# A change to a kernel

A Trainium2 kernel in raw Bass. Each change is traced through the code before it is run; then its result is given, and at the end why.

## The inputs

From the reference program:

~~~python
D_MODEL = 1024
BATCH = 1
SEQ = 512
DEPTH = 1
DEC_BATCH = 8
DEC_SEQ = 8
PAST_LEN = 2048
PAGE_SIZE = 128
MIX_W = D_MODEL
ATT_W = MIX_W // 2
SGU_W = MIX_W - ATT_W
N_ATT_HEADS = 8
D_V = ATT_W // N_ATT_HEADS
D_QK = D_V // 2
N_SGU_GROUPS = 8
SGU_GC = SGU_W // N_SGU_GROUPS
CHUNK = 128
IN_W = 3 * ATT_W + 2 * SGU_W
N_EXPERT_GROUPS = 4
EXPERTS_PER_GROUP = 4
N_EXPERTS = N_EXPERT_GROUPS * EXPERTS_PER_GROUP
TOP_K_IN_GROUP = 2
D_EXPERT = D_MODEL // 2
Q_BLOCK = 128
KV_PAGES_PER_STEP = 8
EPS = 1e-6
kernel_name = "hymba_diffattn_sgu_hmoe_step"
F32 = jnp.float32
_drawn_inputs = setup_inputs
def setup_inputs(seed: int = 0) -> dict:
    key = jax.random.key(seed)
    ks = iter(jax.random.split(key, 48))
    def nrm(shape, scale):
        return jax.random.normal(next(ks), shape, F32) * scale
    n_pages = PAST_LEN // PAGE_SIZE
    n_pool = (5 * DEC_BATCH * n_pages) // 4
    page_table = jax.random.permutation(next(ks), n_pool)[:DEC_BATCH * n_pages].reshape(DEC_BATCH, n_pages).astype(jnp.int32)
    L = DEPTH
    return {
        "x_prompt": nrm((BATCH, SEQ, D_MODEL), 1.0),
        "x_sample": nrm((DEC_BATCH, DEC_SEQ, D_MODEL), 1.0),
        "cache_k": nrm((L, n_pool, PAGE_SIZE, N_ATT_HEADS, 2 * D_QK), 1.0),
        "cache_v": nrm((L, n_pool, PAGE_SIZE, N_ATT_HEADS, D_V), 1.0),
        "page_table": page_table,
        "c_prompt": nrm((BATCH, D_MODEL), 1.0),
        "c_sample": nrm((DEC_BATCH, D_MODEL), 1.0),
        "w_ada": nrm((L, D_MODEL, 6 * D_MODEL), 0.5 * D_MODEL ** -0.5),
        "b_ada": nrm((L, 6 * D_MODEL), 0.02),
        "g_pre_mix": 1.0 + nrm((L, D_MODEL), 0.05),
        "g_post_mix": 1.0 + nrm((L, D_MODEL), 0.05),
        "g_pre_ffn": 1.0 + nrm((L, D_MODEL), 0.05),
        "g_post_ffn": 1.0 + nrm((L, D_MODEL), 0.05),
        "w_in": nrm((L, D_MODEL, IN_W), D_MODEL ** -0.5),
        "lam_q1": nrm((L, D_QK), 0.1),
        "lam_k1": nrm((L, D_QK), 0.1),
        "lam_q2": nrm((L, D_QK), 0.1),
        "lam_k2": nrm((L, D_QK), 0.1),
        "g_subln": 1.0 + nrm((L, D_V), 0.05),
        "sgu_ln_g": 1.0 + nrm((L, SGU_W), 0.05),
        "sgu_ln_b": nrm((L, SGU_W), 0.02),
        "sgu_ws": nrm((L, N_SGU_GROUPS, CHUNK, CHUNK), CHUNK ** -0.5),
        "sgu_bs": 1.0 + nrm((L, N_SGU_GROUPS, CHUNK), 0.02),
        "w_out": nrm((L, MIX_W, D_MODEL), MIX_W ** -0.5),
        "w_rg": nrm((L, D_MODEL, N_EXPERT_GROUPS), D_MODEL ** -0.5),
        "b_rg": nrm((L, N_EXPERT_GROUPS), 0.01),
        "w_re": nrm((L, D_MODEL, N_EXPERTS), D_MODEL ** -0.5),
        "b_re": nrm((L, N_EXPERTS), 0.01),
        "w_gate": nrm((L, N_EXPERTS, D_MODEL, D_EXPERT), D_MODEL ** -0.5),
        "w_up": nrm((L, N_EXPERTS, D_MODEL, D_EXPERT), D_MODEL ** -0.5),
        "w_down": nrm((L, N_EXPERTS, D_EXPERT, D_MODEL), D_EXPERT ** -0.5),
    }
def setup_inputs(seed=0):
    import zlib
    import numpy as np
    out = dict(_drawn_inputs(seed))
    spreads = {}
    factors = {'g_post_ffn': 4.085,
     'lam_q1': 3.72,
     'lam_k1': 4.334,
     'lam_q2': 3.919,
     'lam_k2': 3.804,
     'sgu_bs': 4.377,
     'b_re': 7.126}
    for name, (base, spread) in spreads.items():
        noise = np.random.default_rng([zlib.crc32(name.encode()), seed]).standard_normal(out[name].shape)
        drawn = base * np.exp(spread * noise) if base else spread * noise
        out[name] = __import__('jax').numpy.asarray(drawn.astype(out[name].dtype))
    for name, factor in factors.items():
        out[name] = (out[name] * factor).astype(out[name].dtype)
    return out
~~~

## The kernel

This version passes the check below. Parts that the changes do not touch are left out, as marked.

~~~python
import math
from contextlib import ExitStack
import numpy as np
import concourse.bass as bass
from concourse import mybir
ALU = mybir.AluOpType
ACT = mybir.ActivationFunctionType
F32 = mybir.dt.float32
I32 = mybir.dt.int32
AX = mybir.AxisListType.X
P = 128
D = 1024
KC = D // P
SEQ = 512
SB, ST, NS = 8, 8, 64
TOK = SEQ + NS
NT = 5
# ... lines 18 to 20 left out
H, DV, DQK = 8, 64, 32
# ... lines 22 to 31 left out
HALF = P // 2
# ... lines 33 to 46 left out
def constant_table():
# ... lines 48 to 71 left out
    cols["half"] = np.full((P, H), -0.5)
# ... lines 73 to 87 left out
    at["index"] = at["row"][0], OVER
# ... lines 89 to 91 left out
class Layout:
    RING, X, HT, MP = 0, 6 * UNIT, 6 * UNIT + 5120, 6 * UNIT + 9728
    QKT, V, MIX, CST = MP + 4096, MP + 8704, MP + 11264, MP + 16384
    def __init__(self, sb, ps, where, ncst):
        self.sb, self.ps, self.where = sb, ps, where
# ... lines 97 to 99 left out
        self.hT = self.at(self.HT, KC * TOK).rearrange("p (k t) -> p k t", k=KC)
        self.qT = self.at(self.QKT, HP * TOK).rearrange("p (h t) -> p h t", h=HP)
        self.kT = self.at(self.QKT + HP * TOK, HP * TOK).rearrange("p (h t) -> p h t", h=HP)
        self.v = self.at(self.V, NT * 512).rearrange("p (t n) -> p t n", t=NT)
        self.mix = self.at(self.MIX, NT * D).rearrange("p (t n) -> p t n", t=NT)
        self.n_small = 0
    def at(self, off, n, p0=0, p1=P):
        return self.sb[p0:p1, off:off + n]
    def cst(self, name, p1=P):
        off, n = self.where[name]
        return self.at(self.CST + off, n, 0, p1)
    def take(self, n):
        off = self.small + self.n_small
        self.n_small += n
        return off
def chain(eng, sem, count):
    def link(ins):
        count[0] += 1
        ins.then_inc(sem, 1)
        eng.wait_ge(sem, count[0])
    link.count, link.sem = count, sem
    return link
ADA = [[0, 1, 2, 3], [1, 2, 3, 4], [1, 2, 3, 4]]
WIN = [4, 5, 0, 5, 2]
WIN_ORDER = ["k", "s", "u", "v", "q"]
# ... lines 125 to 130 stand in the diff
W_OUT = [2, 3]
EXPERT = [4, 5, 0, 1, 2, 3, 6, 7]
STATIC = [("ada", 0, j, s) for j, s in enumerate(ADA[0])] + [("win", 0, c, s) for c, s in enumerate(WIN[:3])] + \
         [("ada", r, j, s) for r in (1, 2) for j, s in enumerate(ADA[r])] + \
         [("win", 0, 3 + c, s) for c, s in enumerate(WIN[3:])]
ATTEND_SLOT = 3
ADA_SEQS = 9
def fills(kind, r, j):
    n = STATIC.index(next(u for u in STATIC if u[:3] == (kind, r, j)))
    return sum(u[3] == STATIC[n][3] for u in STATIC[:n + 1])
STATIC_USES = [sum(u[3] == s for u in STATIC) for s in range(8)]
def expert_slot(e, kind):
# ... lines 143 to 153 stand in the diff
class Program:
    def __init__(self, nc, a, o, where, ncst, ctx):
        self.spent, self.gathered, self.left = [], [], {}
        self.nc, self.a, self.o, self.ctx, self.ncst = nc, a, o, ctx, ncst
        sb = ctx.enter_context(nc.sbuf_tensor("sb", [P, Layout.CST + ncst + 528], F32))
        self.PS = ctx.enter_context(nc.psum_tensor("ps", [P, 8, 512], F32))
        self.L = Layout(sb, self.PS, where, ncst)
        L = self.L
        self.ints = ctx.enter_context(nc.sbuf_tensor("ints", [P, 112], I32))
        self.ck, self.cv = (a[n].rearrange("l n (j r) h d -> (l n j) (r h d)", r=ROWKEYS)
                            for n in ("cache_k", "cache_v"))
        self.dve_chain, self.pool_chain = self.lasting("dve_chain"), self.lasting("pool_chain")
        self.dve_count, self.pool_count = [0], [0]
        self.ring_full = [self.lasting(f"ring_full{s}") for s in range(8)]
        self.pages_full = [self.lasting(f"pages_full{s}") for s in range(6)]
        self.cst_in = self.lasting("cst_in")
        self.table_in = self.lasting("table_in")
        self.apart = self.lasting("apart")
        self.ada_done, self.mod_sb, self.mod_out, self.pages_in = (
            self.lasting(n) for n in ("ada_done", "mod_sb", "mod_out", "pages_in"))
        self.staged = self.lasting("staged")
        self.mod_outs = self.lasting("mod_outs")
        self.mod = nc.dram_tensor("mod_rows", (NS + 1, 6 * D), F32).ap()
        self.h2 = nc.dram_tensor("h2_rows", (TOK, D), F32).ap()
# ... lines 178 to 200 left out
    def up(self, sem, value):
        return value + self.left.get(id(sem), 0)
# ... lines 203 to 206 left out
    def condition(self, block):
        nc, a, L, PS = self.nc, self.a, self.L, self.PS
# ... lines 209 to 231 left out
        scale, shift = (L.at(c0 + 72 * i, 72).rearrange("p (k c) -> p k c", k=KC) for i in range(2))
# ... lines 233 to 235 left out
        half = self.stats[:, 44:45]
# ... lines 237 to 260 left out
        def _(pool):
            pool.memset(self.cS, 0.0).then_inc(zeroed, 1)
            pool.memset(half, -0.5).then_inc(half_set, 1)
            link = chain(pool, pchain, self.pool_count)
            pool.wait_ge(half_set, 1)
            for t in range(NT):
# ... lines 267 to 270 left out
                pool.tensor_tensor(self.rstd[0:n, t:t + 1], self.rstd[0:n, t:t + 1], half[0:n], ALU.pow
# ... lines 272 to 278 left out
        def _(act):
# ... lines 280 to 283 left out
            def evac(t):
                n = rows(t)
                act.wait_ge(tr_done, t + 1)
                act.activation(L.hT[:, 0:4, t * P:t * P + n],
                               PS[:, 2 * (t % 2), :].rearrange("p (k t) -> p k t", k=4)[:, :, 0:n],
                               ACT.Copy).then_inc(ev_a, 1)
# ... lines 290 to 300 left out
            for j in range(4):
                src = a["b_ada"].rearrange("a (r j n) -> a j r n", r=3, j=4)[:, j]
                for r in range(1, 3):
                    act.dma_start(self.bada[32 * j:32 * j + ADA_SEQS, r, :],
                                  src[0, r].partition_broadcast(ADA_SEQS)).then_inc(self.g_in, 16)
        @block.vector
        def _(dve):
# ... lines 308 to 334 left out
            link(dve.tensor_tensor(out4(scale), cols[:, 2:4, :, 0:ADA_SEQS], col4(g_pre), ALU.mult))
            dve.tensor_tensor(out4(shift), cols[:, 0:2, :, 0:ADA_SEQS], col4(b_sh), ALU.add).then_inc(cols_ready, 1)
            link(dve.tensor_tensor(out4(scale), out4(scale), col4(b_sc), ALU.add))
# ... lines 338 to 340 left out
            for k in range(KC):
                h = L.hT[:, k, 0:SEQ]
                dve.tensor_scalar(h, h, scale[:, k, 0:1], shift[:, k, 0:1], ALU.mult, ALU.add).then_inc(self.h_ready, 1)
            hs = L.hT[:, :, SEQ:TOK].rearrange("p k (b t) -> p k b t", b=SB)
            by_seq = lambda x: x[:, :, 1:ADA_SEQS].unsqueeze(3).to_broadcast([P, KC, SB, ST])
            link(dve.tensor_tensor(hs, hs, by_seq(scale), ALU.mult))
# ... lines 347 to 379 left out
        PS, L = self.PS, self.L
# ... lines 381 to 383 left out
        PS, L = self.PS, self.L
# ... lines 385 to 390 left out
    def spatial_weights_pe(self, pe):
        PS, L = self.PS, self.L
        pe.wait_ge(self.cst_in, 16)
        pe.wait_ge(self.ws_masked, 1)
        pe.wait_ge(self.post_ev, NT)
# ... lines 396 to 399 left out
        PS, L = self.PS, self.L
# ... lines 401 to 405 left out
    def load_unit(self, sp, unit):
        kind, r, j, slot = unit
        if kind == "ada":
            src = self.a["w_ada"][0].rearrange("(k p) n -> p k n", p=P)[:, 2 * j:2 * j + 2, 2048 * r:2048 * (r + 1)]
            dst = self.L.ring[slot].rearrange("p (k n) -> p k n", k=2)
        else:
            col = 512 * WIN_COL[WIN_ORDER[j]]
            src = self.a["w_in"][0, :, col:col + 512].rearrange("(k p) n -> p k n", p=P)
            dst = self.L.ring[slot].rearrange("p (k n) -> p k n", k=KC)
        sp.dma_start(dst, src).then_inc(self.ring_full[slot], 16)
    def ada_round(self, pe, r):
        bank, n = 7, ADA_SEQS if r else 32
        if r:
            pe.wait_ge(self.mod_sb, 4 * r - 3)
        for u, s in enumerate(ADA[r]):
            pe.wait_ge(self.ring_full[s], 16 * fills("ada", r, u))
            w = self.L.ring[s].rearrange("p (k n) -> p k n", k=2)
            for k in range(2):
                for j in range(4):
                    ins = pe.matmul(self.PS[32 * j:32 * j + n, bank, :], self.cS[:, 2 * u + k, 0:n],
# ... lines 426 to 444 left out
    def project(self, block):
        nc, a, o, L, PS = self.nc, self.a, self.o, self.L, self.PS
        grp_done, evac_done, post_done, post_ev = (self.sem(n) for n in ("grp_done", "evac_done", "post_done",
# ... lines 448 to 453 left out
        self.grp_done, self.evac_done, self.post_done, self.post_ev = grp_done, evac_done, post_done, post_ev
        self.u_done = u_done
        summed = self.summed = self.sem("summed")
        half = self.half = L.mix[0:NS, 3, 0:512]
# ... lines 458 to 460 left out
        E = self.E = [L.at(L.X + 512 * i, 512) for i in range(4)]
# ... lines 462 to 467 left out
        s0 = NT * WIN_ORDER.index("s")
# ... lines 469 to 474 left out
        def _(sp):
            for u in STATIC[6:]:
                before = [x for x in STATIC[:STATIC.index(u)] if x[3] == u[3]][-1]
                if before[0] == "win":
                    sp.wait_ge(grp_done, NT * (before[2] + 1))
# ... lines 480 to 486 left out
        def _(pool):
# ... lines 488 to 498 left out
            for t in range(NT):
# ... lines 500 to 502 left out
                pool.tensor_tensor(self.stats[0:n, 11:12], self.stats[0:n, 10:11], L.cst("half", n)[:, 0:1],
                                   ALU.pow).then_inc(rs_done, 1)
            pool.wait_ge(vs_ready, 4)
            pool.dma_start(o["sgu_prompt"][0, 0], E[(s0 + 3) % 4]).then_inc(vs_out, 16)
            pool.wait_ge(vs_ready, 5)
            pool.dma_start(o["sgu_sample"][0].rearrange("b t n -> (b t) n"), E[(s0 + 4) % 4][0:NS]).then_inc(vs_out, 16)
        @block.scalar
        def _(act):
            for n, (c, t) in enumerate(groups):
                r = rows(t)
                act.wait_ge(grp_done, n + 1)
                if t == 4:
                    act.wait_ge(summed, n // NT + 1)
                src = PS[0:r, n % 4, :]
                if n >= 4:
                    cb, tb = groups[n - 4]
                    if cb in "sk":
                        act.wait_ge(post_done, posts_to(n - 4))
# ... lines 521 to 526 left out
                if c in "su":
                    act.activation(E[n % 4][0:r], src, ACT.Gelu_apprx_tanh).then_inc(evac_done, 1)
                else:
                    act.activation(E[n % 4][0:r], src, ACT.Copy).then_inc(evac_done, 1)
                    act.wait_ge(evac_done, n + 1)
                    act.dma_start(k_o[t], E[n % 4][0:r]).then_inc(k_outs[n % 4], 16)
# ... lines 533 to 535 left out
        def _(dve):
            link = chain(dve, dchain, self.dve_count)
            def post(m):
                c, t = groups[m]
                r, i = rows(t), posts_to(m) - 1
                dve.wait_ge(post_done, i + 1)
                if c == "s" and t == 4:
                    dve.wait_ge(self.w8_made, 2)
                bank = PS[:, 4 + i % 2, :]
                if c == "s":
                    bias = self.bsT if t < 4 else self.bs8
                    dve.tensor_tensor(L.mix[0:r, t, 512:].rearrange("p (g n) -> p g n", g=H),
                                      bank[0:r].rearrange("p (g n) -> p g n", g=H),
                                      bias[0:r].unsqueeze(2).to_broadcast([r, H, 64]), ALU.add).then_inc(post_ev, 1)
                else:
                    dve.tensor_copy(L.kT[:, :, t * P:t * P + r],
                                    bank.rearrange("p (h t) -> p h t", h=HP)[:, :, 0:r]).then_inc(post_ev, 1)
            for n, (c, t) in enumerate(groups):
                r = rows(t)
                e = E[n % 4][0:r]
                if t == 4:
                    dve.wait_ge(grp_done, n + 1)
                    link(dve.tensor_copy(half, PS[NS:P, n % 4, :]))
                    dve.tensor_tensor(PS[0:NS, n % 4, :], PS[0:NS, n % 4, :], half, ALU.add).then_inc(summed, 1)
                if c == "s":
# ... lines 561 to 563 left out
                    dve.wait_ge(evac_done, n + 1)
# ... lines 565 to 570 left out
                elif c == "u":
                    if t == 0:
                        post(n - 1)
                        dve.wait_ge(post_ev, posts_to(n - 1))
                    dve.wait_ge(evac_done, n + 1)
                    dve.tensor_tensor(L.mix[0:r, t, 512:], e, L.mix[0:r, t, 512:], ALU.mult).then_inc(u_done, 1)
                if (c, t) == ("u", 2):
# ... lines 578 to 586 left out
                    for j in range(2):
                        last = dve.tensor_tensor_reduce(out=L.mix[:, j, 0:32], in0=lam[:, 64 * j:64 * j + 32],
                                                        in1=lam[:, 64 * j + 32:64 * j + 64], scale=1.0, scalar=0.0,
# ... lines 590 to 592 left out
                if (c, t) in ADA_AFTER:
                    if ADA_AFTER.index((c, t)) == 0:
                        dve.wait_ge(self.g_in, 16 * 8)
                    self.mod_evac(dve, ADA_AFTER.index((c, t)) + 1)
# ... lines 597 to 603 left out
        def _(pe):
            def post(m):
                c, t = groups[m]
                r, i = rows(t), posts_to(m) - 1
                if i >= 2:
                    pe.wait_ge(post_ev, i - 1)
                bank = PS[:, 4 + i % 2, :]
                if c == "s":
# ... lines 612 to 614 left out
                    for g in range(H):
                        w = self.wmT[:, g, :] if t < 4 else self.w8[:, g, :, :]
                        w = w.rearrange("p b t -> p (b t)") if t == 4 else w
                        for c in COLS[:-(-r // 64)]:
                            last = pe.matmul(bank[c:c + 64, 64 * g:64 * g + 64], w[:, c:c + 64],
                                             E[m % 4][0:r, 64 * g:64 * g + 64], start=True, stop=True)
                else:
                    pe.wait_ge(evac_done, m + 1)
                    for h in range(HP):
                        last = pe.transpose(bank[:, P * h:P * h + r], E[m % 4][0:r, P * h:P * h + P],
                                            L.cst("ident", r)[:, 0:r])
                last.then_inc(post_done, 1)
            for n, (c, t) in enumerate(groups):
# ... lines 628 to 633 left out
                if n >= 4:
                    pe.wait_ge(evac_done, n - 3)
# ... lines 636 to 647 left out
                last.then_inc(grp_done, 1)
# ... lines 649 to 656 left out
                if (c, t) in ADA_AFTER:
                    self.ada_round(pe, ADA_AFTER.index((c, t)) + 1)
    def load_pages(self, pool, cache, b, half, slot, k):
        index = self.ints[:, 80 + slot:81 + slot]
        pool.tensor_copy(index, self.ints[:, bass.ds(64 + 2 * b + half, 1)]).then_inc(self.staged, 1)
        pool.wait_ge(self.staged, k + 1)
        self.stand_apart(pool)
        pool.indirect_dma_start(self.L.ring[slot], None, cache,
                                bass.IndirectOffsetOnAxis(ap=index, axis=0)).then_inc(self.pages_full[slot], 16)
# ... lines 666 to 673 left out
    def power(self, pool, link, ss, n, r, scale, done):
        link(pool.tensor_scalar(ss[0:r], ss[0:r], scale, EPS, ALU.mult, ALU.add))
        pool.tensor_tensor(ss[0:r], ss[0:r], self.L.cst("half", r)[:, 0:n], ALU.pow).then_inc(done, 1)
    def attend_prompt(self, block):
        nc, a, o, L, PS = self.nc, self.a, self.o, self.L, self.PS
        (s_done, s_read, exp_done, a_ready, t_done, at_done, pv_done, o_read, ss_ready, ss_power) = (
            self.sem("c_" + n) for n in ("scores", "scores_read", "exp", "weights", "transposed", "evacuated",
                                         "pv", "o_read", "ss_ready", "ss_power"))
        dchain, pchain, zeroed = self.dve_chain, self.pool_chain, self.sem("c_zeroed")
        squared, v_out, lam_exp = self.sem("c_squared"), self.sem("v_out"), self.sem("lam_exp")
        self.mix_done, self.past_in, self.k_tr = self.sem("c_mix_done"), self.sem("d_past_in"), self.sem("d_k_tr")
        self.sample = dict(kt_act=self.sem("d_kt_act"), kt_dve=self.sem("d_kt_dve"))
        self.v_out = v_out
        self.setup, self.s_read_c, self.o_read_c = self.sem("d_setup"), s_read, o_read
        grp_done, evac_done, post_done, post_ev = self.grp_done, self.evac_done, self.post_done, self.post_ev
        n0 = L.X + 2048
        osb, sq = L.at(n0, 512), L.at(n0 + 512, 512)
        nm, sums, cf, r1 = (L.at(n0 + 1024 + 64 * i, 64) for i in range(4))
        slot = L.ring[ATTEND_SLOT]
        pb = [[slot[:, 1024 * i + 512 * j:1024 * i + 512 * j + 512] for j in range(2)] for i in range(3)]
        at = [slot[:, 3072 + 512 * i:3584 + 512 * i].rearrange("p (b q) -> p b q", b=4) for i in range(2)]
        ss = self.stats[:, 16:24]
        lam = self.lam
        work = [(i, h) for i in range(4) for h in range(H)]
        N = len(work)
        E = self.E
# ... lines 700 to 713 stand in the diff
            sp.wait_ge(self.mod_out, 16 * 2)
            sp.wait_ge(self.mod_outs, 16 * 8)
        @block.gpsimd
        def _(pool):
            link = chain(pool, pchain, self.pool_count)
            pool.wait_ge(self.lam_sum, 1)
            pool.wait_ge(grp_done, 3 * NT)
            self.load_pages(pool, self.ck, 0, 0, K_SLOT[0][0], 0)
            pool.wait_ge(self.ada_done, 3)
            self.load_pages(pool, self.ck, 0, 1, K_SLOT[0][1], 1)
            self.load_pages(pool, self.cv, 0, 0, V_SLOT[0], 2)
            link(pool.memset(L.mix[:, 4, 0:512], 0.0))
            unused = self.y_rows[FIXED * P:(LAST[0] + 1) * P].rearrange("(i q p) n -> p i q n", i=WIDE - 1, p=HALF)
            for c in range(2):
                cols = slice(512 * c, 512 * c + 512)
                pool.dma_start(unused[:, :, 3, cols], L.mix[0:HALF, 4:5, 0:512].to_broadcast([HALF, WIDE - 1, 512])
# ... lines 730 to 741 stand in the diff
            self.power(pool, link, ss, H, P, 1.0 / DV, ss_power)
            pool.wait_ge(zeroed, 64)
        @block.scalar
        def _(act):
            def project(c, t):
                r, src = rows(t), PS[0:rows(t), bank_of(c, t), :]
                act.wait_ge(grp_done, group_at(c, t) + 1)
# ... lines 749 to 759 stand in the diff
                    act.activation(L.v[0:r, t, :], src, ACT.Copy).then_inc(evac_done, 1)
# ... lines 761 to 768 stand in the diff
                    for j in range(2):
                        q = 2 * n + j
                        act.wait_ge(s_read, q + 1)
                        act.activation(pb[n % 3][j][:, 0:w], pb[n % 3][j][:, 0:w], ACT.Exp, bias=nm[:, q:q + 1],
                                       scale=-1.0, accum_out=sums[:, q:q + 1]).then_inc(exp_done, 1)
                if n >= 2:
                    m = n - 2
                    i, h = work[m]
                    act.wait_ge(t_done, m + 1)
                    if m >= 2:
                        act.wait_ge(pv_done, m - 1)
                    act.activation(at[m % 2][:, 0:i + 1, :],
                                   PS[:, 4 + m % 2, 0:P * (i + 1)].rearrange("p (b q) -> p b q", q=P),
                                   ACT.Copy).then_inc(at_done, 1)
                for c, t, part in beside(n):
                    if c != "turn" and part == 3:
                        project(c, t)
                if n == N - 3:
                    act.wait_ge(post_done, 3 * NT)
                    act.dma_start(L.at(L.X, PAST), a["past_bias"]).then_inc(self.past_in, 16)
        @block.vector
        def _(dve):
# ... lines 791 to 803 stand in the diff
                dve.wait_ge(exp_done, 2 * m + 2)
                link(dve.reciprocal(cf[:, q:q + 1], sums[:, q + 1:q + 2]))
                link(dve.scalar_tensor_tensor(cf[:, q:q + 1], sums[:, q:q + 1], lam[:, 133:134], cf[:, q:q + 1],
                                              ALU.mult, ALU.mult))
                dve.scalar_tensor_tensor(p1, p2, cf[:, q:q + 1], p1, ALU.mult, ALU.add).then_inc(a_ready, 1)
            heads = osb.rearrange("p (h d) -> p h d", h=H)
            def taken(i):
                dve.wait_ge(pv_done, H * (i + 1))
                l1 = sums[:, 16 * i:16 * i + 16].rearrange("p (h j) -> p h j", j=2)[:, :, 0]
                link(dve.reciprocal(r1[:, 0:H], l1))
                dve.tensor_tensor(heads, PS[:, 6, :].rearrange("p (h d) -> p h d", h=H),
                                  r1[:, 0:H].unsqueeze(2).to_broadcast([P, H, DV]), ALU.mult).then_inc(o_read, 1)
            def squares(i):
                dve.wait_ge(o_read, i + 1)
                dve.tensor_tensor(sq, osb, osb, ALU.mult).then_inc(squared, 1)
                dve.wait_ge(squared, i + 1)
                dve.tensor_reduce(ss, sq.rearrange("p (h d) -> p h d", h=H), AX, ALU.add).then_inc(ss_ready, 1)
            def normed(i):
                dve.wait_ge(ss_power, i + 1)
                link(dve.tensor_tensor(heads, heads, ss.unsqueeze(2).to_broadcast([P, H, DV]), ALU.mult))
                dve.tensor_tensor(L.mix[:, i, 0:512].rearrange("p (h d) -> p h d", h=H), heads,
                                  self.gsub.unsqueeze(1).to_broadcast([P, H, DV]), ALU.mult).then_inc(self.mix_done, 1)
                dve.wait_ge(self.mix_done, i + 1)
            dve.wait_ge(self.mod_sb, 9)
            dve.wait_ge(self.ada_done, 3)
            dve.wait_ge(lam_exp, 1)
# ... lines 830 to 835 stand in the diff
                    w, q = P * (i + 1), 2 * n
                    if n >= 3:
                        dve.wait_ge(t_done, n - 2)
                    for j in range(2):
                        dve.wait_ge(s_done, 2 * n + j + 1)
                        dve.tensor_tensor_reduce(out=pb[n % 3][j][:, 0:w], in0=PS[:, 2 * (n % 2) + j, 0:w],
                                                 in1=self.dist_bias[:, h, 384 - P * i:512], scale=-1.0, scalar=3e38,
                                                 op0=ALU.add, op1=ALU.min,
                                                 accum_out=nm[:, q + j:q + j + 1]).then_inc(s_read, 1)
                if n >= 1:
                    weights(n - 1)
# ... lines 847 to 854 stand in the diff
                    if n % H == 3:
                        squares(n // H - 1)
                    if n % H == 4:
                        normed(n // H - 1)
            taken(3)
            squares(3)
            dve.wait_ge(s_read, 2 * N)
            self.place_queries(dve)
            normed(3)
        @block.tensor
        def _(pe):
            def product(c, t, part):
                number = WIN_ORDER.index(c)
                w = L.ring[WIN[number]].rearrange("p (k n) -> p k n", k=KC)
                bank = bank_of(c, t)
# ... lines 870 to 878 stand in the diff
                        last = pe.matmul(PS[:, bank, :], L.hT[:, k, t * P:t * P + P], w[:, k, :],
                                         start=k == 0, stop=k == KC - 1)
                else:
                    for c0, k in ((0, part), (NS, part + KC // 2)):
                        last = pe.matmul(PS[c0:c0 + NS, bank, :], L.hT[:, k, SEQ:TOK], w[:, k, :],
                                         start=part == 0, stop=part == KC // 2 - 1)
                if part == 3:
                    last.then_inc(grp_done, 1)
# ... lines 887 to 902 stand in the diff
                    if n == 0:
                        pe.wait_ge(evac_done, 3 * NT)
# ... lines 905 to 911 stand in the diff
                                  L.kT[r:r + 32, h // 2, 0:P * (i + 1)], start=True, stop=True).then_inc(s_done, 1)
                if 2 <= n < N + 2:
                    m = n - 2
# ... lines 915 to 920 stand in the diff
                    last.then_inc(t_done, 1)
                if n == N:
                    pe.wait_ge(s_read, 2 * N)
                    self.turn_keys(pe, 0, 0, 0)
                for c, t, part in beside(n):
                    if c == "turn":
                        turn(t)
                    else:
                        product(c, t, part)
                if n >= 3:
                    m = n - 3
                    i, h = work[m]
                    pe.wait_ge(at_done, m + 1)
                    if h == 0:
                        pe.wait_ge(evac_done, group_at("v", i) + 1)
                        if i:
                            pe.wait_ge(o_read, i)
                    for c in COLS:
                        for b in range(i + 1):
                            last = pe.matmul(PS[c:c + 64, 6, DV * h:DV * h + DV],
                                             at[m % 2][:, b, c:c + 64],
                                             L.v[:, b, DV * h:DV * h + DV], start=b == 0, stop=b == i)
                    last.then_inc(pv_done, 1)
    def place_queries(self, dve):
# ... lines 945 to 955 left out
    def turn_keys(self, pe, b, ch, par):
        slot = K_SLOT[par][ch // 2]
# ... lines 958 to 969 left out
    def attend_sample(self, block):
        nc, a, L, PS = self.nc, self.a, self.L, self.PS
# ... lines 972 to 979 left out
        self.sample.update(s_read=s_read, pt=pt_done, pv=pv_done, at_act=at_act,
                           at_dve=at_dve, o_lo=o_lo, o_ready=o_ready, o_out=o_out)
# ... lines 982 to 984 left out
        S = [L.at(n0 + 2048 + 2112 * i, 2112) for i in range(2)]
# ... lines 986 to 1013 left out
        def _(pool):
            def refill(b, par, k, count):
                if k:
                    for half in range(2):
                        pool.wait_ge(k_tr, 16 * b + 8 * half + 8)
                        self.load_pages(pool, self.ck, b + 2, half, K_SLOT[par][half], count + half)
                if differs(b, 0):
                    for half in range(2):
                        if half == 0:
                            pool.wait_ge(pv_done, b)
                        if differs(b, SB) and differs(b, SB - 1):
                            self.load_pages(pool, self.cv, b, half, V_SLOT[half], count + (2 if k else 0) + half)
                    if not differs(b, SB - 2):
                        pool.wait_ge(k_tr, 16 * (SB - 1))
                        for half in range(2):
                            self.load_pages(pool, self.cv, SB - 1, half, LAST_V_SLOT[half], count + 2 + half)
# ... lines 1030 to 1044 left out
        def _(act):
            def evac(b, ch):
                for h in range(2):
# ... lines 1048 to 1050 left out
                    elif differs(b, 0):
                        act.wait_ge(s_done, 5 * b - 2 + ch)
                    act.activation(kt[ch % 2][:, h, :], PS[:, h, :], ACT.Copy).then_inc(kt_act, 1)
            def summed(f):
                act.wait_ge(pv_done, f + 1)
                act.activation(osb, PS[NS:P, 7, 0:256], ACT.Copy).then_inc(o_hi, 1)
            def step(b, par, keys, vals):
# ... lines 1058 to 1060 left out
                if not isinstance(b, int) or b >= 2:
                    summed(b - 2)
# ... lines 1063 to 1065 left out
                if vals:
# ... lines 1067 to 1069 left out
                    act.activation(at[:, 0:8, :], PS[:, 6, :].rearrange("p (g n) -> p g n", g=8),
                                   ACT.Copy).then_inc(at_act, 1)
                if keys:
                    evac(b, 3)
                if vals:
                    act.wait_ge(pt_done, 3 * f + 3)
                    act.activation(at[0:NS, 16, :], PS[0:NS, 6, 0:NS], ACT.Copy).then_inc(at_act, 1)
# ... lines 1077 to 1082 left out
        def _(dve):
            dve.wait_ge(self.setup, HP + 1)
            def evac(b, ch):
                for h in (2, 3):
# ... lines 1087 to 1089 left out
                    elif differs(b, 0):
                        dve.wait_ge(s_done, 5 * b - 2 + ch)
                    dve.tensor_copy(kt[ch % 2][:, h, :], PS[:, h, :]).then_inc(kt_dve, 1)
            def bias_max(b, ch, par):
# ... lines 1094 to 1096 left out
                dve.tensor_tensor_reduce(out=S[par][:, 512 * ch:512 * ch + n],
                                         in0=PS[:, 4 + (par + ch) % 2, 0:n],
                                         in1=past[:, 512 * ch:512 * ch + n] if ch < 4 else own,
                                         scale=1.0, scalar=-3e38, op0=ALU.add, op1=ALU.max,
# ... lines 1101 to 1104 left out
            def summed(f, par):
                dve.wait_ge(o_hi, f + 1)
                dve.wait_ge(pv_done, f + 1)
                dve.tensor_tensor(osum.rearrange("p g d -> p (g d)"), PS[0:NS, 7, 0:256], osb,
                                  ALU.add).then_inc(o_lo, 1)
                dve.wait_ge(o_lo, f + 1)
                dve.tensor_tensor(osum, osum, L.cst("diag", NS).unsqueeze(2).to_broadcast([NS, 4, DV]),
                                  ALU.mult).then_inc(o_own, 1)
                dve.wait_ge(o_own, f + 1)
                if not isinstance(f, int) or f >= 2:
                    dve.wait_ge(o_out[par], 8 * (f - par))
                dve.tensor_reduce(om[par], osum.rearrange("p g d -> p d g"), AX, ALU.add
                                  ).then_inc(o_ready, 1)
            def step(b, par, keys, vals):
# ... lines 1119 to 1121 left out
                if not isinstance(b, int) or b >= 2:
                    summed(b - 2, par)
# ... lines 1124 to 1161 left out
        def _(pe):
            def scores(b, ch, par):
                bank = PS[:, 4 + (par + ch) % 2, :]
# ... lines 1165 to 1169 left out
                for h in range(HP):
                    rhs = kt[ch % 2][:, h, :] if ch < 4 else L.kT[:, h, SEQ:TOK]
                    last = pe.matmul(bank[32 * h:32 * h + 32, 0:512 if ch < 4 else NS], qst[par][:, h, :], rhs,
                                     start=True, stop=True)
                last.then_inc(s_done, 1)
            def weights(f, part, par):
                if part:
                    pe.wait_ge(at_act if part == 1 else at_dve, 2 * f + 1 if part == 1 else f + 1)
# ... lines 1178 to 1183 left out
                if part < 2:
                    for g in range(8):
                        page = 8 * part + g
# ... lines 1187 to 1193 left out
            def values(f):
# ... lines 1195 to 1199 left out
                for half in range(2):
                    slot = V_SLOT[half] if differs(f, SB - 1) else LAST_V_SLOT[half]
                    pe.wait_ge(self.pages_full[slot], 16 + 16 * f if differs(f, SB - 1) else 8 * SB + 16)
                    vp = L.ring[slot].rearrange("p (g n) -> p g n", g=NPAGE // 2)
                    for g in range(NPAGE // 2):
                        page = half * 8 + g
# ... lines 1206 to 1238 left out
            pe.wait_ge(self.evac_done, 5 * NT)
            pe.wait_ge(self.post_ev, 3 * NT)
# ... lines 1241 to 1247 left out
    def merge(self, block):
        nc, a, L, PS = self.nc, self.a, self.L, self.PS
# ... lines 1250 to 1298 left out
        self.slotf, self.chosen, self.part = slotf, take("chosen", 10), take("part", 10)
# ... lines 1300 to 1307 left out
        halves, summed = self.sem("e_halves"), self.sem("e_summed")
        half = L.at(L.V + 2048, 512, 0, NS)
# ... lines 1310 to 1344 left out
        def _(act):
            def evac_mix(i):
# ... lines 1347 to 1350 left out
                act.activation(mixT[i % 2][:, 0:4, 0:n],
                               PS[:, 0, :].rearrange("p (k t) -> p k t", k=4)[:, :, 0:n], ACT.Copy).then_inc(ev_a, 1)
            def evac_h2(i):
# ... lines 1354 to 1357 left out
                act.activation(h2T[i % 2][:, 0:4, 0:m],
                               PS[:, 5, :].rearrange("p (k t) -> p k t", k=4)[:, :, 0:m], ACT.Copy).then_inc(h2_ev, 1)
# ... lines 1360 to 1380 left out
            for i, t in enumerate(ORDER):
# ... lines 1382 to 1384 left out
                else:
                    act.wait_ge(summed, 2)
# ... lines 1387 to 1405 left out
        def _(dve):
# ... lines 1407 to 1436 left out
            for i, t in enumerate(ORDER):
# ... lines 1438 to 1441 left out
                if t == 4:
                    for f, c in enumerate((i % 2, 1 - i % 2)):
                        bank = proj_bank(i, c)
                        dve.wait_ge(halves, f + 1)
                        link(dve.tensor_copy(half, PS[NS:P, bank, :]))
                        dve.tensor_tensor(PS[0:NS, bank, :], PS[0:NS, bank, :], half, ALU.add).then_inc(summed, 1)
                        dve.wait_ge(summed, f + 1)
# ... lines 1449 to 1570 left out
            link(dve.tensor_tensor(ob, ovpre.unsqueeze(1).to_broadcast([P, OVER, NE]),
                                   L.cst("index").unsqueeze(2).to_broadcast([P, OVER, NE]), ALU.is_le))
# ... lines 1573 to 1672 left out
    def scale(self, act, t):
# ... lines 1674 to 1676 left out
        act.activation(y, y, ACT.Copy, scale=self.weights[0:n, t, 0:1]).then_inc(self.scaled, 1)
# ... lines 1678 to 1683 left out
    def experts(self, block):
        nc, L, PS = self.nc, self.L, self.PS
        x_tr, xt_d = self.x_tr, self.xt_d
        (xt_a, g_done, u_done, sg_done, h_done, h_tr, ht_ev, d_done, y_a, y_d, ix_done) = (
            self.later(n) for n in ("xt_a", "gate", "up", "silu", "h", "h_tr", "ht_ev", "down",
                                         "y_a", "y_d", "index"))
# ... lines 1690 to 1705 left out
        def bank(b, n):
# ... lines 1707 to 1764 left out
        def _(act):
            def evac_x(e, par, n):
                act.wait_ge(x_tr, self.up(x_tr, e + 1))
                act.activation(tile_of("xT", par, KC, n)[:, 0:4, :], bank(2, n), ACT.Copy).then_inc(xt_a, 1)
            evac_x(0, 0, P)
            for e in range(MAIN + 1):
# ... lines 1771 to 1781 left out
                if e >= 1:
# ... lines 1783 to 1785 left out
                    act.activation(result(e - 1)[:, 0:512], PS[0:before, 5, :], ACT.Copy).then_inc(y_a, 1)
                if here:
                    act.wait_ge(h_tr, self.up(h_tr, e + 1))
                    act.activation(tile_of("hT", par, FC, n), bank(4, n), ACT.Copy).then_inc(ht_ev, 1)
                if e == MAIN - 1:
                    self.scale(act, 0)
            for t in range(1, EARLY):
                self.scale(act, t)
        @block.vector
        def _(dve):
            link = chain(dve, self.dve_chain, self.dve_count)
            sl = self.slotf.rearrange("p t j -> p (t j)")
            chosen, part = self.chosen, self.part
            ga, g = self.ga[0:2], self.ga[2]
            def choose():
                w = self.weights.rearrange("p t j -> p (t j)")
                for x, wx in zip(LAST, (chosen, part)):
                    link(dve.tensor_tensor(wx, self.G[:, :, x], self.G[:, :, x + 1], ALU.subtract))
                    link(dve.tensor_tensor(wx, wx, w, ALU.mult))
                for t in range(NT):
                    for i, wx in enumerate((chosen, part)):
# ... lines 1807 to 1809 left out
                for t in range(NT):
                    for i, wx in enumerate((chosen, part)):
                        half = selT[:, t, HALF * i:HALF * i + HALF]
                        last = dve.scalar_tensor_tensor(half, self.R[:, 2 * t + 1, 0:HALF], wx[:, 2 * t + 1:2 * t + 2],
                                                        half, ALU.mult, ALU.add)
                last.then_inc(sel_made, 1)
            def rows_to_gather():
                link(dve.tensor_scalar(part, sl, float(P * LAST[0]), None, ALU.is_ge))
                link(dve.scalar_tensor_tensor(part, sl, float(P * LAST[0] + P), part, ALU.is_lt, ALU.mult))
                link(dve.scalar_tensor_tensor(part, sl, float(P * LAST[1]), part, ALU.is_ge, ALU.add))
                link(dve.scalar_tensor_tensor(part, sl, -float(ZERO_ROW), part, ALU.add, ALU.mult))
                link(dve.tensor_tensor(self.ints[:, 32:42], sl, part, ALU.subtract))
# ... lines 1822 to 1959 left out
    def later_tiles(self, block):
        nc, L, PS = self.nc, self.L, self.PS
        (ix, xg_in, x_tr, xt, gate, silu, h_done, h_tr, ht, down, y_ready, y_out, up, self.added) = (
            self.later(n, n == "xg_in") for n in ("index", "xg_in", "x_tr", "xt", "gate", "silu", "h", "h_tr", "ht", "down",
# ... lines 1964 to 1998 left out
        def _(pool):
            def tile(j):
                index = self.ints[:, 60:61]
                pool.tensor_copy(index, self.ints[:, bass.ds(j + MAIN, 1)]).then_inc(ix, 1)
                pool.wait_ge(ix, self.up(ix, j + 1))
                self.stand_apart(pool)
                pool.indirect_dma_start(xg, None, self.h2,
                                        bass.IndirectOffsetOnAxis(ap=index, axis=0)).then_inc(xg_in, 16)
# ... lines 2007 to 2021 left out
        def _(act):
            def tile(j):
                act.wait_ge(x_tr, self.up(x_tr, j + 1))
                act.activation(xT[:, 0:512], PS[:, 2, :], ACT.Copy).then_inc(xt, 1)
# ... lines 2026 to 2028 left out
                act.activation(hT, PS[:, 4, :], ACT.Copy).then_inc(ht, 1)
                act.wait_ge(down, self.up(down, j + 1))
                act.activation(y[:, 0:512], PS[:, 5, :], ACT.Copy).then_inc(y_ready, 1)
# ... lines 2032 to 2087 left out
    def combine(self, block):
        a, o, L, PS = self.a, self.o, self.L, self.PS
# ... lines 2090 to 2096 left out
        def _(pe):
            for t in range(NT):
# ... lines 2099 to 2108 left out
                elif t % 2 == 0:
# ... lines 2110 to 2127 left out
        def _(act):
            for t in range(NT):
                n = rows(t)
                if t == 1:
                    self.scale(act, EARLY)
# ... lines 2133 to 2172 left out
OUTS = {"y_prompt": (1, SEQ, D), "y_sample": (SB, ST, D), "k_prompt": (1, 1, SEQ, H, 2 * DQK),
        "v_prompt": (1, 1, SEQ, H, DV), "sgu_prompt": (1, 1, P, 512), "k_sample": (1, SB, ST, H, 2 * DQK),
        "v_sample": (1, SB, ST, H, DV), "sgu_sample": (1, SB, ST, 512)}
def build(nc, a, o):
    where, table, _ = constant_table()
    with ExitStack() as ctx:
        p = Program(nc, a, o, where, table.shape[1], ctx)
        with nc.Block() as block:
            p.condition(block)
            p.project(block)
# ... lines 2183 to 2201 left out
~~~

## The check

Each version is built for the chip and then run in the instruction-level simulator with its race detector on. The run must end, and the outputs must be finite and agree with the reference within bounds. A version can fail by a data race, a semaphore race, a deadlock, NaN or inf, wrong values, a read of memory that it has not written, or a refusal by the build. The simulator fills memory that was never written with NaN and refuses most reads of bytes that still belong to an earlier tile.

## Change 1, to the kernel above

~~~diff
--- before.py
+++ after.py
@@ -125,6 +125,7 @@
 WIN_COL = {"q": 0, "k": 1, "v": 2, "u": 3, "s": 4}
 ADA_AFTER = [("s", 2), ("u", 1)]
 BESIDE = WIN_ORDER[3:]
+BESIDE_TILES = [0, 4, 1, 2, 3]
 K_SLOT = [[0, 1], [2, 3]]
 V_SLOT = [4, 5]
 LAST_V_SLOT = K_SLOT[0]
@@ -143,11 +144,13 @@
     q = 3 * e + kind
     slot = EXPERT[q % 8]
     return slot, STATIC_USES[slot] + (slot in W_OUT) + q // 8 + 1
+def turn_at(t):
+    return BESIDE_TILES.index(t)
 def group_at(c, t):
-    return 3 * NT + len(BESIDE) * t + (c == "v")
+    return 3 * NT + len(BESIDE) * turn_at(t) + (c == "v")
 def beside(n):
     t, k = n // H + 1, n % H
-    if n >= 4 * H:
+    if t > 3:
         return []
     return [[("q", t, 0), ("q", t, 1)], [("q", t, 2)], [("q", t, 3)], [("turn", t, 0)],
             [("v", t, 0)], [("v", t, 1)], [("v", t, 2)], [("v", t, 3)]][k]
@@ -700,14 +703,14 @@
         v_o = [o["v_prompt"][0, 0, t * P:(t + 1) * P].rearrange("t h d -> t (h d)") for t in range(4)] + \
             [o["v_sample"][0].rearrange("b t h d -> (b t) (h d)")]
         def bank_of(c, t):
-            return 6 if (c, t) == ("v", 0) else 7
+            return {("v", 0): 6, ("q", 4): 5, ("v", 4): 4}.get((c, t), 7)
         self.spent += [(s_done, 2 * N), (exp_done, 2 * N), (a_ready, N), (t_done, N), (at_done, N), (pv_done, N),
                        (ss_ready, 4), (ss_power, 4), (squared, 4), (v_out, 16 * NT), (lam_exp, 1),
                        (self.lam_sum, 1), (self.summed, NT), (grp_done, 5 * NT), (post_done, 3 * NT)]
         self.gathered += [(zeroed, 64), (self.table_in, 64), (self.pages_in, 16 * NPAGE // 2)]
         @block.sync
         def _(sp):
-            for t in range(NT):
+            for t in BESIDE_TILES:
                 sp.wait_ge(evac_done, group_at("v", t) + 1)
                 sp.dma_start(v_o[t], L.v[0:rows(t), t, :]).then_inc(v_out, 16)
             sp.wait_ge(v_out, 16 * NT)
@@ -730,12 +733,13 @@
                                ).then_inc(zeroed, 16)
                 pool.dma_start(unused[:, WIDE - 2, 2, cols], L.mix[0:HALF, 4, 0:512]).then_inc(zeroed, 16)
             for i in range(3):
+                if i == 2:
+                    pool.wait_ge(grp_done, group_at("q", 3) + 1)
+                    self.load_pages(pool, self.ck, 1, 0, K_SLOT[1][0], 3)
+                    pool.wait_ge(grp_done, group_at("v", 3) + 1)
+                    self.load_pages(pool, self.cv, 0, 1, V_SLOT[1], 4)
                 pool.wait_ge(ss_ready, i + 1)
                 self.power(pool, link, ss, H, P, 1.0 / DV, ss_power)
-            pool.wait_ge(grp_done, group_at("q", 4) + 1)
-            self.load_pages(pool, self.ck, 1, 0, K_SLOT[1][0], 3)
-            pool.wait_ge(grp_done, group_at("v", 4) + 1)
-            self.load_pages(pool, self.cv, 0, 1, V_SLOT[1], 4)
             pool.wait_ge(pv_done, N)
             self.load_pages(pool, self.ck, 1, 1, K_SLOT[1][1], 5)
             pool.wait_ge(ss_ready, 4)
@@ -749,11 +753,12 @@
                 if t == 4:
                     act.wait_ge(self.summed, 4 + (c == "v"))
                 if c == "q":
-                    if t == 0:
+                    i = turn_at(t)
+                    if i == 0:
                         act.wait_ge(self.u_done, NT)
-                    elif t >= 2:
-                        act.wait_ge(post_done, 2 * NT + t - 1)
-                    act.activation(E[t % 2][0:r], src, ACT.Copy, scale=DQK ** -0.5).then_inc(evac_done, 1)
+                    elif i >= 2:
+                        act.wait_ge(post_done, 2 * NT + i - 1)
+                    act.activation(E[i % 2][0:r], src, ACT.Copy, scale=DQK ** -0.5).then_inc(evac_done, 1)
                 else:
                     if t == 0:
                         act.wait_ge(post_done, 2 * NT)
@@ -761,8 +766,9 @@
             act.wait_ge(self.lam_sum, 1)
             act.activation(lam[:, 130:132], lam[:, 128:130], ACT.Exp).then_inc(lam_exp, 1)
             act.wait_ge(self.ada_done, 3)
-            project("q", 0)
-            project("v", 0)
+            for t in BESIDE_TILES[:2]:
+                for c in "qv":
+                    project(c, t)
             for n in range(N + 2):
                 if n < N:
                     w = P * (work[n][0] + 1)
@@ -791,13 +797,14 @@
             link = chain(dve, dchain, self.dve_count)
             def turned(t):
                 r = rows(t)
-                dve.wait_ge(post_done, 2 * NT + t + 1)
+                dve.wait_ge(post_done, 2 * NT + turn_at(t) + 1)
                 dve.tensor_copy(L.qT[:, :, t * P:t * P + r],
                                 PS[:, 7, :].rearrange("p (h t) -> p h t", h=HP)[:, :, 0:r]).then_inc(post_ev, 1)
             def summed(c):
                 dve.wait_ge(grp_done, group_at(c, 4) + 1)
-                link(dve.tensor_copy(self.half, PS[NS:P, 7, :]))
-                dve.tensor_tensor(PS[0:NS, 7, :], PS[0:NS, 7, :], self.half, ALU.add).then_inc(self.summed, 1)
+                bank = bank_of(c, 4)
+                link(dve.tensor_copy(self.half, PS[NS:P, bank, :]))
+                dve.tensor_tensor(PS[0:NS, bank, :], PS[0:NS, bank, :], self.half, ALU.add).then_inc(self.summed, 1)
             def weights(m):
                 w, q = P * (work[m][0] + 1), 2 * m
                 p1, p2 = pb[m % 3][0][:, 0:w], pb[m % 3][1][:, 0:w]
@@ -830,6 +837,9 @@
             link(dve.tensor_tensor(lam[:, 132:133], lam[:, 130:131], lam[:, 131:132], ALU.subtract))
             link(dve.tensor_scalar(lam[:, 133:134], lam[:, 132:133], -1.0, -LAM_INIT, ALU.mult, ALU.add))
             turned(0)
+            summed("q")
+            summed("v")
+            turned(4)
             for n in range(N + 1):
                 if n < N:
                     i, h = work[n]
@@ -847,8 +857,6 @@
                 for c, t, part in beside(n):
                     if c == "turn":
                         turned(t)
-                    elif t == 4 and part == 3:
-                        summed(c)
                 if n < N and n >= H:
                     if n % H == 2:
                         taken(n // H - 1)
@@ -870,9 +878,11 @@
                 if part == 0:
                     if t == 0:
                         pe.wait_ge(self.ring_full[WIN[number]], 16 * fills("win", 0, number))
+                    elif t < 4:
+                        pe.wait_ge(post_ev, 2 * NT + turn_at(t) + (c == "v"))
                     else:
-                        pe.wait_ge(post_ev, 2 * NT + t + (c == "v"))
-                    if c == "q" and t >= 2:
+                        pe.wait_ge(post_ev, 2 * NT)
+                    if c == "q" and 2 <= t < 4:
                         pe.wait_ge(evac_done, group_at("v", t - 1) + 1)
                 if t < 4:
                     for k in (2 * part, 2 * part + 1):
@@ -887,16 +897,20 @@
             def turn(t):
                 r = rows(t)
                 pe.wait_ge(evac_done, group_at("q", t) + 1)
+                if t == 4:
+                    pe.wait_ge(post_ev, 2 * NT + 1)
                 for h in range(HP):
-                    last = pe.transpose(PS[:, 7, P * h:P * h + r], E[t % 2][0:r, P * h:P * h + P],
+                    last = pe.transpose(PS[:, 7, P * h:P * h + r], E[turn_at(t) % 2][0:r, P * h:P * h + P],
                                         L.cst("ident", r)[:, 0:r])
                 last.then_inc(post_done, 1)
             pe.wait_ge(self.mod_sb, 9)
-            for part in range(4):
-                product("q", 0, part)
-            for part in range(4):
-                product("v", 0, part)
-            turn(0)
+            for t in BESIDE_TILES[:2]:
+                for c in "qv":
+                    for part in range(4):
+                        product(c, t, part)
+                    if (c, t) == ("q", 4):
+                        turn(0)
+            turn(4)
             for n in range(N + 3):
                 if n < N:
                     i, h = work[n]
@@ -905,7 +919,7 @@
                     if n >= 2:
                         pe.wait_ge(s_read, 2 * (n - 1))
                     if h == 0:
-                        pe.wait_ge(post_ev, 2 * NT + i + 1)
+                        pe.wait_ge(post_ev, 2 * NT + turn_at(i) + 1)
                     for j in range(2):
                         r = 32 * (2 * (h % 2) + j)
                         pe.matmul(PS[:, 2 * (n % 2) + j, 0:P * (i + 1)], L.qT[r:r + 32, h // 2, P * i:P * i + P],
@@ -915,6 +929,8 @@
                     pe.wait_ge(a_ready, m + 1)
                     if m >= 2:
                         pe.wait_ge(at_done, m - 1)
+                    else:
+                        pe.wait_ge(evac_done, group_at("v", 4) + 1)
                     for b in range(work[m][0] + 1):
                         last = pe.transpose(PS[:, 4 + m % 2, P * b:P * b + P], pb[m % 3][0][:, P * b:P * b + P],
                                             L.cst("ident"))
~~~

### Trace

1. Hunks in diff order:
   - `BESIDE_TILES = [0, 4, 1, 2, 3]`.
   - `turn_at`, `group_at` and `beside`: tile 4 gets turn 1, and the loop keeps tiles 1 to 3.
   - `bank_of`: v0 in bank 6, q4 in 5, v4 in 4, the rest in 7.
   - SP: order of the `v_out` stores.
   - Pool: loads numbered 3 and 4 (slots 2 and 5) move before the third `power`.
   - ScalarE `project`: `E[i % 2]` and its `post_done` wait go by turn; the prologue does four groups.
   - VectorE: `turned` by turn; `summed` takes its bank; both `summed` calls and `turned(4)` move into the prologue.
   - TensorE: waits in `product`, `turn`, the prologue, the score wait, and the wait before transposes m=0,1.

2. Group numbers. `group_at` gives q0=15, v0=16, q4=17, v4=18, q1=19, v1=20, q2=21, v2=22, q3=23, v3=24. TensorE issues q0, v0, q4, v4, then q at k=2 and v at k=7 for tiles 1, 2, 3. ScalarE evacuates in that order. So `grp_done` and `evac_done` count one per group and end at 25 = 5*NT.
   `beside(24)` has t=4 and returns []; `beside(34)` has t=5 and also returns []. The last product, v3, is at n=23.

3. `post_done` stands at 10 before the block. turn(0) makes 11, turn(4) 12, turn(1) 13, turn(2) 14, turn(3) 15. `turned` waits for 10 + turn + 1, which matches in each case, and `post_ev` follows the same numbers to 15 = 3*NT. The sum agrees with the later `pe.wait_ge(self.post_ev, 3 * NT)`.

4. Bank 7. Question: can a product or transpose land there too soon?
   - q0 follows `mod_sb` 9, and turn(0) waits for `evac_done` 16.
   - turn(4) waits for `post_ev` 11, so `turned(0)` has read.
   - q1 waits for `post_ev` 12, after `turned(4)`; turn(1) waits for `evac_done` 20; v1 waits for 13.
   - q2 waits for `post_ev` 13 and `evac_done` 21, so v1 is out. q3 waits for 14 and 23.
   
   For q1 the skipped evac wait concerns v0, which is in bank 6, and v4, in bank 4. Bank 7 closes.

5. Banks 4 and 5. The posts of k and s used them; `pe.wait_ge(post_ev, 2 * NT)` before q4 and v4 puts all ten reads first. The next writers are the weight transposes: m=0 in bank 4 and m=1 in bank 5. Both wait `evac_done` 19, which follows evacuation of q4 (18) and v4 (19), and those follow `summed` 4 and 5. For m>=2 the `at_done` wait remains. In the prologue VectorE works on bank 5 while TensorE writes bank 4 or 7, so the two do not share a bank. Bank 6 gets v0, and the first PV product waits for its evacuation.

6. Deadlock in the prologue.
   - TensorE: q0, v0, q4, turn(0) [evac 16], v4, turn(4) [evac 18, post_ev 11].
   - ScalarE: q0 [grp 16], v0 [17], q4 [18, summed 4], v4 [19, summed 5].
   - VectorE: turned(0) [post 11], summed q [grp 18], summed v [grp 19], turned(4) [post 12].
   
   The TensorE work behind grp 16 to 18 needs only loads, `mod_sb` 9 and `post_ev` 10. ScalarE then gives 16, turn(0) gives 11, and VectorE frees q4. v4 is issued before turn(4), so grp 19 comes without turn(4). No cycle exists.

7. `E` buffers. q0 uses E[0], q4 E[1], q1 E[0], q2 E[1], q3 E[0]. The waits are `post_done` 11 for q1 (turn 0 read E[0]), 12 for q2 (turn 4 read E[1]) and 13 for q3 (turn 1 read E[0]). q4 now overwrites E[1], but `u_done` NT was waited for at q0, so the u reads are over. `turn` reads `E[turn_at(t) % 2]`, the same index.

8. `self.half`, now used twice in a row. `link(dve.tensor_copy(self.half, PS[NS:P, bank, :]))` orders each copy before its add. Suspicion: the second copy overwrites `half` while the q add still reads it. The wait between them is `grp_done` 19, which does not depend on the q add. Formerly the evacuation, turn and `turned` of q4 lay between.
   Both instructions are on VectorE, whose queue the Trainium skill's VectorE and TensorE pages call strict FIFO. The later operation writes what the earlier one only reads, which is not the read-after-write hazard that the VectorE page measures. That page's held rule applies too: the q add last read PSUM from partition 0, and the copy reads PSUM from partition 64, another quadrant, so it starts only after earlier Vector instructions finish. On the machine the pair is ordered. What remains is whether the race detector demands a semaphore here; the page does not say.
   The add's own result is waited for by ScalarE through `summed`. Counts are 3 from k, s, u, then 4 and 5, matching `4 + (c == "v")`. `half` lies in `mix[0:NS, 3, 0:512]`, and `normed(3)` writes there far later.

9. Pool. Slot 2 holds the q weights, and grp 24 is q3, now the last q product. Slot 5 holds the v weights, and grp 25 is v3, the last v product. `staged` indices stay 0,1,2,3,4,5. For stalls: Pool waits at i=2 for n=23 of TensorE, while `power` for i=0 and 1 has already been issued. VectorE needs the third `power` only at `normed(2)`, n=28, so TensorE can reach n=23 without it. No loop forms.

10. Scores and outputs. At n=8, 16, 24 the wait is `post_ev` 13, 14, 15; turns 1, 2, 3 occur at n=3, 11, 19, before those. PV for row block i waits for `evac_done` of its v tile: 17, 21, 23, 25. SP waits in `BESIDE_TILES` order for 17, 19, 21, 23, 25, rising. `work` covers prompt tiles only, so early q4 and v4 feed no scores or PV sooner.

11. Earlier writes of `L.v[:, 4]` and the sample columns of `L.qT`. Any earlier tenants of those bytes are in omitted lines. The visible guards are `post_done` 10, `mod_sb` 9 and `ada_done` 3, which precede the same engines' earlier tile-0 writes; omitted tenants stay undecided.

12. Forecast. No printed count, bank or order breaks. The riskiest new access is the second copy into `self.half` right behind the q add. It is closed by VectorE's order together with the quadrant change in `PS[NS:P, bank, :]`. If the version fails, a reported race there is likeliest. A pass is expected.

Verdict before the run: it passes the check (chance of passing: 68 in 100).

### Result

The version failed with a data race.

~~~text
RaceCondition: Single-core race (core 0)
WRITE(sb) without proper synchronization with prior op READ(sb) which is DVE instruction #106, but this WRITE is only synchronized with DVE instructions through #105.
Prior Instruction I-1284 : DVE TensorTensor wait:S[dve_chain]>=31 out=[dt.float32@ps_set+2560:[[4096, 64], [1, 512]]] in=[dt.float32@ps_set+2560:[[4096, 64], [1, 512]], dt.float32@sb_set+48640:[[53085, 64], [1, 512]]] op=AluOpType.add  update:S[summed]++1
Current Instruction I-1286 : DVE TensorCopy wait:S[grp_done]>=19 out=[dt.float32@sb_set+48640:[[53085, 64], [1, 512]]] in=[dt.float32@ps_set+264192:[[4096, 64], [1, 512]]]  update:S[dve_chain]++1
~~~

## Trying a fix

Step 8 found this pair. Instruction #106, I-1284, is the q add reading `self.half` in bank 5; I-1286 is the v copy overwriting it. Its `grp_done` 19 does not cover the add, so synchronization ends at #105. VectorE must wait for the add's own `summed` count.

~~~diff
--- before.py
+++ after.py
@@ -806,4 +806,5 @@
                 link(dve.tensor_copy(self.half, PS[NS:P, bank, :]))
                 dve.tensor_tensor(PS[0:NS, bank, :], PS[0:NS, bank, :], self.half, ALU.add).then_inc(self.summed, 1)
+                dve.wait_ge(self.summed, 4 + (c == "v"))
             def weights(m):
                 w, q = P * (work[m][0] + 1), 2 * m
~~~

The q add raises `summed` to 4 and VectorE waits for 4 before the v copy, so the read of `half` is over. The wait for 5 follows the v add likewise. Only VectorE raises `summed`, each wait follows its own increment, and no count changes, so no deadlock arises. What remains is a second fault behind the first, most likely in omitted tenants of `L.v[:, 4]` or the sample columns of `L.qT`. Chance of passing: 84 in 100.

The patched version passed the check.

The run confirms that waiting for the q add's `summed` 4 cures the fault: the semaphore now orders the read before the overwrite. It gives up only VectorE's freedom to start that copy before the add's count arrives. The wait for 5 after the v add answers no reported race and was not tested alone. The try speaks of `self.half` in bank 5; the buffer lies in SBUF, and bank 5 holds the add's other input and its output. The forecast's remark on omitted tenants was a guess at left-out lines. The patched version was not run on a chip.

## Why change 1 failed

The rule comes from the message: the checker wants a wait or an explicit drain that covers the earlier read before the bytes are overwritten, even when both instructions are on VectorE.

In the earlier kernel `turned(4)` lay between the two `summed` calls. It waited for a turn that needs the evacuation of q4, and that evacuation waits for `summed` 4.

On a chip only the checker would likely object (not run). The Trainium skill's VectorE page gives a model in which an instruction whose PSUM input starts in another quadrant than the last one is held until earlier Vector instructions finish; the add reads PSUM from partition 0, the copy from 64. The page calls this a model without a vendor document.

The trace in hindsight. Step 8 reached the exact pair and even noted that "the evacuation, turn and `turned` of q4 lay between" before. It then closed the suspicion with Vector order and the quadrant change, an argument about the chip, and left open whether the detector demands a semaphore. Step 12 took that as closure, although the check includes the race detector. For the strict FIFO the page to cite is the TensorE page.

The printed code shows the convention that the patched version follows. In `merge` the same copy and add on `half` are followed by `dve.wait_ge(summed, f + 1)` before the next trip. `normed` ends with `dve.wait_ge(self.mix_done, i + 1)`, which puts its read of `heads` before the next `taken` writes them. In `project` successive `half` copies are five groups apart, and TensorE's `evac_done` wait there passes through `summed`.

The counts and banks of steps 2 to 5 hold.

To carry over. When a change brings two uses of one scratch buffer next to each other on VectorE, find the wait or explicit drain that covers the last read before the next overwrite; this race detector asks for one even where engine order would keep the pair apart.
